# A change to a kernel

A Trainium2 kernel in raw Bass. Each change is traced through the code before it is run; then its result is given, and at the end why.

## The inputs

From the reference program:

~~~python
D_MODEL = 1024
BATCH = 1
SEQ = 512
DEPTH = 1
DEC_BATCH = 8
DEC_SEQ = 1
PAST_LEN = 4096
PAGE_SIZE = 128
PLE_DIM = 256
N_HEADS = 16
QK_NOPE = 64
QK_ROPE = 32
V_HEAD = 64
Q_LORA = 384
KV_LORA = 256
ROPE_THETA = 10000.0
ATTN_SCALE = (QK_NOPE + QK_ROPE) ** -0.5
Q_BLOCK = 128
C_CONV = 512
CONV_WIDTH = 31
CONV_STATE = CONV_WIDTH - 1
N_GROUPS = 4
EXPERTS_PER_GROUP = 8
N_EXPERTS = N_GROUPS * EXPERTS_PER_GROUP
TOP_K = 2
D_EXPERT = 256
MOE_BLOCK = 128
DN_ALPHA = (2 * DEPTH) ** 0.25
DN_BETA = (8 * DEPTH) ** -0.25
LN_EPS = 1e-5
RMS_EPS = 1e-6
NEG_INF = -1e30
OFF_KV = Q_LORA
OFF_KR = OFF_KV + KV_LORA
OFF_CONV = OFF_KR + QK_ROPE
OFF_GA = OFF_CONV + 2 * C_CONV
OFF_GB = OFF_GA + D_MODEL
D_IN = OFF_GB + D_MODEL
IN_OFFSETS = (OFF_KV, OFF_KR, OFF_CONV, OFF_GA, OFF_GB)
kernel_name = "hybrid_conv_mla_hiermoe_deepnorm_step"
~~~

## The kernel

This version passes the check below. Parts that the changes do not touch are left out, as marked.

~~~python
from contextlib import ExitStack
import numpy as np
import concourse.bass as bass
from concourse import mybir
F32 = mybir.dt.float32
I32 = mybir.dt.int32
U32 = mybir.dt.uint32
ALU = mybir.AluOpType
ACT = mybir.ActivationFunctionType
AX = mybir.AxisListType
P = 128
D = 1024
NPR = 512
NS = 8
T = NPR + NS
TH = T // 2
KD = D // P
QL, KVL, ROPE, NOPE, VH = 384, 256, 32, 64, 64
KQ, KKV = QL // P, KVL // P
KR = (KVL + ROPE) // 3
HEADS = 16
PAIRS = HEADS // 2
CC = 512
KC = CC // P
CW = 31
NA = KKV + 1 + KQ + 2 * KC
B_CKV, B_KR, B_CQ, B_CA, B_CB = 0, KKV, KKV + 1, KKV + 1 + KQ, KKV + 1 + KQ + KC
PAIRW = 2 * KQ * P + 2 * KKV * P + 2 * KVL
PAGE, NPAGES = 128, 32
NPOOL = 5 * NS * NPAGES // 4
NEXP, NGRP, EPG, DE = 32, 4, 8, 256
CAP = 64
EPAIRS = NEXP // 2
OVB = 2 * T // CAP
SLOTS = (NEXP + OVB) * CAP
EW = KD * 2 * DE + 2 * D
TILES = 5
ROWS = [P, P, P, P, NS]
N_NRM, LN_STEPS, RND, FD = 10, 10, 13, 8
CONV_STEPS = KC * CW
N_INI = 6
R_EXP, R_EXP2, R_RANK, R_SLOT, R_STEPS = 12, 19, 29, 51, 57
H_X2, H_PLE, H_STEPS, HA_STEPS = 10, 11, 14, 6
SCALE = float((NOPE + ROPE) ** -0.5)
ALPHA = float(2.0 ** 0.25)
LN_EPS, RMS_EPS = 1e-5, 1e-6
BIG = 3.0e38
NEG = -1e30
CI, C1, CU, CM = 0, 128, 256, 384
CTHR = CM + 512
CGID = CTHR + 8
CEID = CGID + 32
CEB = CEID + 32
CM8 = CEB + 32
CTOK = CM8 + 16
CVAL = CTOK + 5
CBLK = CVAL + 5
CSEL = CBLK + 16
NCON = CSEL + 32
VQG, VKG, VBD, VLG, VLB, VDW = 0, 3, 5, 9, 13, 17
NVEC = VDW + KC * CW
A_MIX = 0
A_OT = 4160
A_XT = 8320
A_HT = 12480
A_SIGB = A_HT + B_CA * T
A_EXT = A_HT + NA * T
A_EXS = A_EXT + KC * (CW - 1 + NPR)
A_ACC = A_EXS + KC * NS * CW
A_TMP = A_ACC + KC * T + 80
A_PAIR = A_TMP + 3 * T + 8
A_QT = A_PAIR + 2 * PAIRW
A_KT = A_QT + 4 * T
A_V = A_KT + 4 * NPR
A_P = A_V + 2 * NPR
A_PT = A_P + 2 * 1280
A_KRING = A_PT + 2 * 2048
A_RQ = A_KRING + 2 * 3072
A_SML = A_RQ + T
A_END1 = A_SML + 2053
A_RC = A_PT + 80
A_RS = A_RC + T
A_ERING = A_PAIR
A_SG = A_ERING + 2 * 20 * P
A_S = A_SG + T
A_WUV = A_S + 4104
A_PC = A_WUV + 2048
A_PTS = A_PC + 512
A_OLAT = A_PTS + 512
A_OLT = A_OLAT + 256
A_WO = A_OLT + 512
A_WBIG = A_EXT
A_RT = A_WBIG + 8192
A_X1 = A_RT + 2048
A_LN = A_X1 + TILES * D
A_RW = A_LN + 2048
A_X1T = A_RW + 288
A_W0 = A_X1T + 1024
A_W1 = A_OT
A_XG = A_MIX
A_XGT = A_XG + 2048
A_HS = A_XGT + 1024
A_HTS = A_HS + 512
assert A_HTS + 256 <= A_OT
A_Y = A_W1 + 2 * EW
A_PLT = A_Y + 2048
assert A_PLT + 2 * T <= A_EXT
A_ROWS = A_LN
A_WPP = A_W1
A_PG = A_X1T
A_F = A_W0
ARENA = max(A_END1, A_W0 + 2 * EW)
def decoder_layer(nc, a, o):
    ctx = ExitStack()
    with ctx:
        def sb(name, shape, dt=F32):
            return ctx.enter_context(nc.sbuf_tensor(name, shape, dt))
        def sem(name):
            return ctx.enter_context(nc.semaphore(name))
        arena = sb("arena", [P, ARENA])
        ps = ctx.enter_context(nc.psum_tensor("ps", [P, 8, 512], F32))
        def at(off, n):
            return arena[:, off:off + n]
# ... lines 124 to 126 left out
        eps = sb("eps", [P, 2])
        ident, ones, utri, maskw = con[:, CI:CI + P], con[:, C1:C1 + P], con[:, CU:CU + P], con[:, CM:CM + 512]
# ... lines 129 to 141 left out
        def take(n):
            small[0] += n
            return at(small[0] - n, n)
# ... lines 145 to 157 left out
        POFF = [0, 128, 384, 768]
# ... lines 159 to 162 left out
        def sqc(c):
            return at(A_S + c * T, T)
# ... lines 165 to 171 left out
        S = at(A_S, 4104)
# ... lines 173 to 188 left out
        wpp = at(A_WPP, 2 * D).rearrange("p (k n) -> p k n", k=2)
        x1 = at(A_X1, TILES * D).rearrange("p (t n) -> p t n", t=TILES)
        lnr = at(A_LN, 2 * D).rearrange("p (t n) -> p t n", t=2)
        rw = at(A_RW, KD * 36).rearrange("p (k n) -> p k n", k=KD)
        x1T = at(A_X1T, KD * P).rearrange("p (k n) -> p k n", k=KD)
        plT = at(A_PLT, 2 * T).rearrange("p (k t) -> p k t", k=2)
        bst = sb("bst", [P, 2, 6])
        mv = sb("mv", [P, 2])
        rstd = sb("rstd", [P, 2])
        rt = [A_RT]
        def route(n, dt=F32):
            rt[0] += n
            v = at(rt[0] - n, n)
            return v if dt == F32 else v.bitcast(dt)
        def by_tile(n, dt=F32):
            return route(TILES * n, dt).rearrange("p (t n) -> p t n", t=TILES)
        L = by_tile(40)
        gv, gi, ev, ei = by_tile(8), by_tile(8, U32), by_tile(8), by_tile(8, U32)
        gf = route(TILES)
# ... lines 208 to 214 left out
        gates = sb("gates", [P, 2, TILES])
# ... lines 216 to 222 left out
        wx = [at(A_W0, 2 * EW).rearrange("p (x n) -> p x n", x=2), at(A_W1, 2 * EW).rearrange("p (x n) -> p x n", x=2)]
        xg = at(A_XG, 2 * D).rearrange("p (s n) -> p s n", s=2)
        xgT = at(A_XGT, KD * P).rearrange("p (k n) -> p k n", k=KD)
        sgE = at(A_HS, 256)
        hs = at(A_HS + 256, 256)
        htT = at(A_HTS, 256).rearrange("p (c n) -> p c n", c=2)
        yb = at(A_Y, 2 * D).rearrange("p (s n) -> p s n", s=2)
        ln2r = at(A_ROWS, 2 * D).rearrange("p (t n) -> p t n", t=2)
        pgr = at(A_PG, D)
        fb = at(A_F, 10 * D).rearrange("p (s n) -> p s n", s=10)
        fbT = at(A_F + 9 * D, D).rearrange("p (k n) -> p k n", k=KD)
        zeros = at(A_MIX, D)
        x1d = nc.dram_tensor("x1_scratch", (T, D), F32, kind="Internal").ap()
        ybd = nc.dram_tensor("y_scratch", (SLOTS, D), F32, kind="Internal").ap()
        tokd = nc.dram_tensor("token_of_slot", (SLOTS, 1), F32, kind="Internal").ap()
        s_con = sem("s_con")
        s_x = sem("s_x")
        s_w1 = [sem("s_w1a"), sem("s_w1b")]
        s_ini = sem("s_ini")
# ... lines 242 to 307 left out
        s_yz = sem("s_yz")
        s_tk = sem("s_tk")
        s_tl = sem("s_tl")
        s_out = sem("s_out")
        s_wx = [[sem("s_w00"), sem("s_w01")], [sem("s_w10"), sem("s_w11")]]
        s_plw = sem("s_plw")
        s_plg = sem("s_plg")
        s_gt = [[sem("s_gt00"), sem("s_gt01")], [sem("s_gt10"), sem("s_gt11")]]
        s_h = sem("s_h")
        s_hd = sem("s_hd")
        s_hsc = sem("s_hsc")
        s_yo = [sem("s_yoa"), sem("s_yob")]
        s_own = sem("s_own")
        class Moe:
            def __init__(self, n):
                self.ic = sem(n + "ic")
                self.xg = [sem(n + "xga"), sem(n + "xgb")]
                self.xt = sem(n + "xt")
                self.xa = sem(n + "xa")
                self.xd = sem(n + "xd")
# ... lines 328 to 338 left out
        def kpage(s, j):
            return kring[0:KR, s, j * 3 * P:(j + 1) * 3 * P]
        def vpage(s, j):
            return kring[:, s, j * KVL:(j + 1) * KVL]
        def overflow(eng, blocks, body):
            with eng.Fori(0, OVB // 4) as i:
                for s in range(2):
                    with eng.If(blocks > 4 * i + 2 * s):
                        body(EPAIRS + 2 * i + s, s, EPAIRS // 2 + i)
        block = ctx.enter_context(nc.Block())
        @block.sync
        def _(sp):
# ... lines 351 to 384 left out
            def k_pages(r, g, s):
                sp.load(numbers, pages[0:1, bass.ds(8 * (16 * r + g), 4)])
                for j in range(4):
                    pg = sp.snap(numbers[j], min_val=0, max_val=NPOOL - 1)
                    sp.dma_start(kpage(s, j), a["kT"][bass.ds(pg, 1)].rearrange("a p n -> (a p) n")).then_inc(s_k[s], 16)
            def v_pages(r, g, s):
                sp.load(numbers, pages[0:1, bass.ds(8 * (16 * r + g), 4)])
                for j in range(4):
                    pg = sp.snap(numbers[j], min_val=0, max_val=NPOOL - 1)
                    sp.dma_start(vpage(s, j), a["vc"][bass.ds(pg, 1)].rearrange("a p n -> (a p) n")).then_inc(s_k[s], 16)
# ... lines 395 to 430 left out
            sp.wait_ge(s_mt, KD)
            sp.dma_start(x1[:, 0:4], a["x"][0:NPR].rearrange("(t p) n -> p t n", p=P)).then_inc(s_wb, 16)
            sp.dma_start(x1[0:NS, 4], a["x"][NPR:T]).then_inc(s_wb, 16)
            sp.dma_start(lnr[:], a["lnrows"][:, 0:2]).then_inc(s_wb, 16)
            for x in range(2):
# ... lines 436 to 438 left out
            for t in range(TILES):
                sp.wait_ge(s_fd, FD * (t + 1))
                sp.dma_start(x1d[t * P:t * P + ROWS[t]], x1[0:ROWS[t], t]).then_inc(s_x1, 16)
            sp.wait_ge(s_f, TILES)
            sp.dma_start(wbig[:], a["w_plg"]).then_inc(s_plg, 16)
            sp.dma_start(plT[:], a["plT"]).then_inc(s_plw, 16)
            sp.dma_start(ln2r[:], a["lnrows"][:, 2:4]).then_inc(s_plw, 16)
            sp.wait_ge(s_r, R_STEPS)
            sp.dma_start(pgr[:], a["lnrows"][:, 4]).then_inc(s_plw, 16)
            with sp.Fori(1, EPAIRS // 2) as i:
                for s in range(2):
# ... lines 450 to 455 left out
            def weights(p, s, n):
                sp.wait_ge(moe.y, p - 1)
                sp.sem_inc(s_own, 1)
                for x in range(2):
                    e = sp.value_load(ovi[0:1, bass.ds(2 * (p - EPAIRS) + x, 1)], min_val=0, max_val=NEXP - 1)
                    sp.dma_start(wx[s][:, x], a["wexp"][bass.ds(e, 1)].rearrange("a p n -> (a p) n")
                                 ).then_inc(s_wx[s][x], 16)
            overflow(sp, blocks, weights)
            sp.wait_ge(s_ovr, 1)
            sp.dma_start(wpp[:], a["w_plp"]).then_inc(s_plw, 16)
            for t in range(TILES):
                sp.wait_ge(s_hd, H_STEPS * (t + 1))
                sp.dma_start(o["y"][t * P:t * P + ROWS[t]], fb[0:ROWS[t], 6 + t % 2]).then_inc(s_yo[t % 2], 16)
            sp.wait_ge(s_yo[0], 48)
            sp.wait_ge(s_yo[1], 32)
            sp.wait_ge(s_out, 64)
        @block.tensor
        def _(pe):
            mm = nc.tensor.matmul
            tr = nc.tensor.transpose
            pe.wait_ge(s_x, 32)
            def a_block(b, s, n):
                pe.wait_ge(s_w1[s], 16 * n)
                if not (isinstance(b, int) and b < 2):
                    pe.wait_ge(s_ht, b - 1)
                for k in range(KD):
                    for h in range(2):
                        x = mm(ps[:, 2 * s + h, 0:TH], w1[:, s, k], xT[:, k, h * TH:(h + 1) * TH],
                               start=(k == 0), stop=(k == KD - 1))
                x.then_inc(s_ha, 1)
# ... lines 486 to 502 left out
            WQ, WK, WV, WL = 0, 2 * KQ * P, 2 * KQ * P + KKV * P, 2 * KQ * P + 2 * KKV * P
# ... lines 504 to 519 left out
            def gen_kv(p, s):
                pe.wait_ge(s_ga, 4 * p + 1)
                pe.wait_ge(s_gd, 6 * p + 2)
                for c in range(KKV):
                    mm(ps[:, 0, :], pw[:, s, WK + c * P:WK + (c + 1) * P], hT[:, B_CKV + c, 0:NPR],
                       start=(c == 0), stop=(c == KKV - 1))
                for j in range(4):
                    for c in range(KKV):
                        y = mm(ps[:, 1, j * P:(j + 1) * P], hT[:, B_CKV + c, j * P:(j + 1) * P],
                               pw[:, s, WV + c * P:WV + (c + 1) * P], start=(c == 0), stop=(c == KKV - 1))
                y.then_inc(s_g, 1)
            def gen_lat(p, s):
                pe.wait_ge(s_ga, 4 * p + 4)
                pe.wait_ge(s_gd, 6 * p + 5)
                for x in range(2):
                    for c in range(KKV):
                        y = mm(ps[:, 0, (2 * x + c) * NS:(2 * x + c + 1) * NS],
                               pw[0:64, s, WL + x * KVL + c * P:WL + x * KVL + (c + 1) * P],
                               qT[0:64, s, x, NPR:T], start=True, stop=True)
                y.then_inc(s_g, 1)
# ... lines 540 to 572 left out
            def values(p, s):
                pe.wait_ge(s_ta, 4 * (p + 1))
                pe.wait_ge(s_td, 4 * (p + 1))
                for j in range(4):
                    for x in range(2):
                        y = mm(ps[64 * x:64 * x + 64, 7, j * P:NPR], vv[:, s, j, 64 * x:64 * x + 64],
                               pT[:, x, j, j * P:NPR], start=(j == 0), stop=(j == 3))
                y.then_inc(s_o, 1)
# ... lines 581 to 658 left out
            def k_new(r):
                pe.wait_ge(s_ske, 1 + 17 * r + 15)
                for bb in range(4):
                    for c in range(3):
                        y = mm(ps[32 * bb:32 * bb + 32, 4, 0:1], qcur[:, c, bb], knew[:, c, bb:bb + 1],
                               start=(c == 0), stop=(c == 2))
                y.then_inc(s_sk, 1)
            def v_new(r):
                pe.wait_ge(s_rnd, RND * r + 11)
                pe.wait_ge(s_pte, 1 + 18 * r)
                tr(ps[0:NS, 6, 0:P], pnm[:, :], ident).then_inc(s_pt, 1)
                pe.wait_ge(s_pte, 1 + 18 * r + 1)
                pe.wait_ge(s_on, 1 + r)
                pe.sem_inc(s_own, 1)
                for bb in range(4):
                    y = mm(ps[32 * bb:32 * bb + 32, 7, 0:KVL], pnT[:, 32 * bb:32 * bb + 32], ckvs[:, :],
                           start=True, stop=False)
                y.then_inc(s_ov, 1)
            def v_turn(r, g):
                s = g % 2
                pe.wait_ge(s_pcx, 17 * r + g + 2)
                if g == 0:
                    pe.wait_ge(s_ske, 1 + 17 * r + 17)
                elif g >= 2:
                    pe.wait_ge(s_pte, 1 + 18 * r + g)
                for u in range(2):
                    y = tr(ps[:, 4 + s, u * P:(u + 1) * P], pc[:, s, u * P:(u + 1) * P], ident)
                y.then_inc(s_pt, 1)
# ... lines 687 to 699 left out
            def o_turn(r):
                pe.wait_ge(s_on, 1 + r + 1)
                for c in range(KKV):
                    y = tr(ps[:, 6, c * P:(c + 1) * P], olat[:, c * P:(c + 1) * P], ident)
                y.then_inc(s_pt, 1)
# ... lines 705 to 736 left out
            def b_block(j, s, n):
                pe.wait_ge(s_wo[s], 16 * n)
                if isinstance(j, int) and j < 2:
                    pe.wait_ge(s_da, 1 + 16)
                    pe.wait_ge(s_dd, 1 + 8)
                else:
                    pe.wait_ge(s_bt, j - 1)
                for k in range(KD):
                    for h in range(2):
                        y = mm(ps[:, 2 * s + h, 0:TH], wo[:, s, k], oT[:, k, h * TH:(h + 1) * TH],
                               start=(k == 0), stop=(k == KD - 1))
                y.then_inc(s_b, 1)
# ... lines 749 to 784 left out
            mm(ps[:, 7, 0:TILES * 32], ones, pf[:, 0:TILES].rearrange("p t e -> p (t e)"), start=False, stop=True)
            mm(ps[:, 7, 256:288], ones, pf[:, TILES], start=True, stop=True).then_inc(s_rp, 1)
            pe.wait_ge(s_tl, 16)
            tr(ps[:, 6, 0:SLOTS // P], tokrow[:, :], ident[0:SLOTS // P, 0:SLOTS // P]).then_inc(s_rp, 1)
            def experts(m, p, xslot, n):
                w = wx[xslot]
                pe.wait_ge(m.xg[xslot], 16 * n)
                if not (isinstance(p, int) and p == 0):
                    pe.wait_ge(m.xa, p)
                    pe.wait_ge(m.xd, p)
                for k in range(KD):
                    y = tr(ps[:, k // 4, (k % 4) * P:(k % 4 + 1) * P], xg[:, xslot, k * P:(k + 1) * P], ident)
                y.then_inc(m.xt, 1)
                pe.wait_ge(m.xa, p + 1)
                pe.wait_ge(m.xd, p + 1)
                pe.wait_ge(s_wx[xslot][0], 16 * n)
                pe.wait_ge(s_wx[xslot][1], 16 * n)
                for k in range(KD):
                    for x in range(2):
                        y = mm(ps[64 * x:64 * x + 64, 2, :], xgT[:, k, 64 * x:64 * x + 64],
                               w[:, x, k * 512:(k + 1) * 512], start=(k == 0), stop=(k == KD - 1))
                y.then_inc(m.h, 1)
                pe.wait_ge(m.hs, p + 1)
                for c in range(2):
                    y = tr(ps[:, 4, c * P:(c + 1) * P], hs[:, c * P:(c + 1) * P], ident)
                y.then_inc(m.ht, 1)
                pe.wait_ge(m.he, p + 1)
                if not (isinstance(p, int) and p == 0):
                    pe.wait_ge(m.ya, p)
                    pe.wait_ge(m.yd, p)
                for c in range(2):
                    for h in range(2):
                        for x in range(2):
                            o0 = KD * 512 + c * D + h * 512
                            y = mm(ps[64 * x:64 * x + 64, 6 + h, :], htT[:, c, 64 * x:64 * x + 64],
                                   w[:, x, o0:o0 + 512], start=(c == 0), stop=(c == 1))
                y.then_inc(m.y, 1)
            pe.wait_ge(s_r, R_STEPS)
            for s in range(2):
                experts(moe, s, s, 1)
            with pe.Fori(1, EPAIRS // 2) as i:
                for s in range(2):
                    experts(moe, 2 * i + s, s, i + 1)
            blocks = pe.value_load(ovi[0:1, 16:17], min_val=0, max_val=OVB)
            overflow(pe, blocks, lambda p, s, n: experts(moe, p, s, n + 1))
            pe.wait_ge(s_ovr, 1)
            for t in range(TILES):
                n = ROWS[t]
                if t == 0:
                    pe.wait_ge(s_plw, 64)
                    pe.wait_ge(s_plg, 16)
                else:
                    pe.wait_ge(s_hd, H_STEPS * (t - 1) + H_PLE)
                for k in range(2):
                    for h in range(2):
                        mm(ps[0:n, 2 + h, :], plT[:, k, t * P:t * P + n], wpp[:, k, h * 512:(h + 1) * 512],
                           start=(k == 0), stop=(k == 1))
                pe.wait_ge(s_hd, H_STEPS * t + H_X2)
                for k in range(KD):
                    y = tr(ps[:, 4 + k // 4, (k % 4) * P:(k % 4) * P + n], fb[0:n, 4, k * P:(k + 1) * P], ident[0:n, 0:n])
                y.then_inc(s_h, 1)
                pe.wait_ge(s_hsc, HA_STEPS * t + 3)
                for k in range(KD):
                    for h in range(2):
                        y = mm(ps[0:n, h, :], fbT[:, k, 0:n], wbig[:, k, h * 512:(h + 1) * 512],
                               start=(k == 0), stop=(k == KD - 1))
                y.then_inc(s_h, 1)
        @block.scalar
        def _(act):
            av = nc.scalar.activation
            for b in range(2):
                act.wait_ge(s_ha, b + 1)
                av(hTh[:, b], ps[:, 2 * b:2 * b + 2, 0:TH], ACT.Copy).then_inc(s_ht, 1)
            with act.Fori(1, NA // 2) as i:
                for s in range(2):
                    act.wait_ge(s_ha, 2 * i + s + 1)
                    av(hTh[:, bass.ds(2 * i + s, 1)].rearrange("p a h t -> p (a h) t"), ps[:, 2 * s:2 * s + 2, 0:TH],
                       ACT.Copy).then_inc(s_ht, 1)
            act.wait_ge(s_ht, NA)
            av(tmp[64:128, 0], hT[0:64, B_KR], ACT.Copy).then_inc(s_kro, 1)
            act.wait_ge(s_ini, N_INI)
            act.wait_ge(s_ss, 1)
            av(tmph[:, 1], ps[:, 4:6, 0:TH], ACT.Sqrt, bias=eps[:, 0:1], scale=1.0 / KVL).then_inc(s_rt, 1)
            act.wait_ge(s_ss, 2)
            av(tmph[:, 2], ps[:, 6:8, 0:TH], ACT.Sqrt, bias=eps[:, 0:1], scale=1.0 / QL).then_inc(s_rt, 1)
            for c in range(KC):
                av(hT[:, B_CB + c], hT[:, B_CB + c], ACT.Sigmoid).then_inc(s_u, 1)
            def out_q(p, s, x):
                act.wait_ge(s_g, 4 * p + 1 + 2 * x)
                av(qTh[0:64, s, x], ps[0:64, 0:2, 0:TH], ACT.Copy).then_inc(s_ga, 1)
            def out_k(p, s):
                act.wait_ge(s_g, 4 * p + 2)
                for x in range(2):
                    av(kT[0:64, s, x], ps[64 * x:64 * x + 64, 0, :], ACT.Copy).then_inc(s_ga, 1)
            def soft(p, x):
                hh = 2 * p + x
                for n, i in enumerate((0, 2, 1, 3)):
                    act.wait_ge(s_mx, 4 * hh + n + 1)
                    nc.scalar.mul(nb[:, x, i:i + 1], mx[:, x, i:i + 1], -SCALE).then_inc(s_nb, 1)
                    act.wait_ge(s_nb, 4 * hh + n + 1)
                    q = prob[:, x, POFF[i]:POFF[i] + (i + 1) * P]
                    av(q, q, ACT.Exp, bias=nb[:, x, i:i + 1], scale=SCALE, accum_out=rs[:, x, i:i + 1]).then_inc(s_ex, 1)
            def out_p(p, x):
                hh = 2 * p + x
                if not (isinstance(p, int) and p == 0):
                    act.wait_ge(s_o, p)
                for n, (bank, i) in enumerate(((7, 1), (6, 3))):
                    act.wait_ge(s_tp, 3 * hh + n + 2)
                    av(pT[:, x, 0:i + 1, i * P:(i + 1) * P], ps[:, bank, 0:(i + 1) * P].rearrange("p (j q) -> p j q", q=P),
                       ACT.Copy).then_inc(s_ta, 1)
            def out_o(p):
                act.wait_ge(s_o, p + 1)
                dst = oT[:, p, 0:NPR] if isinstance(p, int) else \
                    oT[:, bass.ds(p, 1), 0:NPR].rearrange("p a t -> p (a t)")
                av(dst, ps[:, 7, :], ACT.Copy).then_inc(s_ot, 1)
            def pair(p, s, first=False, last=False):
                q = 1 - s
# ... lines 902 to 926 left out
            for c in range(KC):
                act.wait_ge(s_ln, 2 + c)
                av(sqc(c), aT[:, c], ACT.Square).then_inc(s_sqc, 1)
            act.wait_ge(s_cm, 2)
            av(tmph[:, 1], ps[:, 4:6, 0:TH], ACT.Sqrt, bias=eps[:, 1:2], scale=1.0 / CC).then_inc(s_sqc, 1)
# ... lines 932 to 940 left out
            def gate(r, jj, u):
                act.wait_ge(s_d, 4 + 12 * r + 3 * jj + u + 1)
                if u == 0:
                    act.wait_ge(s_dd, 1 + 4 * r + jj)
                    av(sgh, ps[:, 0:2, 0:TH], ACT.Sigmoid).then_inc(s_da, 1)
                else:
                    av(sigBh[:, bass.ds(4 * r + jj, 1)].rearrange("p a h t -> p (a h) t"), ps[:, 0:2, 0:TH],
                       ACT.Sigmoid).then_inc(s_da, 1)
            def next_block(s, j):
                act.dma_start(er[:, s], a["wgate"][j].rearrange("a p k m -> (a p) k m")
                              ).then_inc(s_er[s], 16)
            with act.Fori(0, 2) as r:
                for half in range(2):
                    for q in range(6):
# ... lines 955 to 966 left out
                        for g in range(lo, hi):
                            if half == 0:
                                act.wait_ge(s_sk, 17 * r + g + 1)
                                av(S[:, g * 256:(g + 1) * 256], ps[:, 4 + g % 2, 0:256], ACT.Copy).then_inc(s_ske, 1)
                            else:
                                if g == 0:
                                    act.wait_ge(s_rnd, RND * r + 10)
                                    av(rsum[:, 16:17], S[:, 4096:4097], ACT.Exp, bias=sm[:, 1:2],
                                       scale=SCALE).then_inc(s_pcx, 1)
                                if g >= 2:
                                    act.wait_ge(s_pt, 18 * r + g)
                                av(pc[:, g % 2], S[:, g * 256:(g + 1) * 256], ACT.Exp, bias=sm[:, 1:2], scale=SCALE,
                                   accum_out=rsum[:, g:g + 1]).then_inc(s_pcx, 1)
                    if half == 0:
                        act.wait_ge(s_sk, 17 * r + 17)
                        av(S[:, 4096:4097], ps[:, 4, 0:1], ACT.Copy).then_inc(s_ske, 1)
            act.wait_ge(s_os, 1)
            av(oT[:, :, NPR:T], ps[:, 4, 0:PAIRS * NS].rearrange("p (k b) -> p k b", k=PAIRS), ACT.Copy).then_inc(s_ose, 1)
            def x1_out(t):
                n = ROWS[t]
                act.wait_ge(s_fx, t + 1)
                if t >= 1:
                    act.wait_ge(s_fl, t)
                for h in range(2):
                    av(x1T[:, 4 * h:4 * h + 4, 0:n], ps[:, 4 + h, :].rearrange("p (k n) -> p k n", k=4)[:, :, 0:n],
                       ACT.Copy).then_inc(s_fe, 1)
            for t in range(TILES):
                act.wait_ge(s_fd, FD * t + 4)
                av(rstd[0:ROWS[t], 0:1], mv[0:ROWS[t], 1:2], ACT.Sqrt, bias=eps[0:ROWS[t], 1:2]).then_inc(s_fa, 1)
                if t >= 1:
                    x1_out(t - 1)
# ... lines 998 to 1002 left out
            def experts(m, p, xs, n):
                act.wait_ge(m.xt, p + 1)
                av(xgT[:, 0:4], ps[:, 0, :].rearrange("p (k n) -> p k n", k=4), ACT.Copy).then_inc(m.xa, 1)
                act.wait_ge(m.h, p + 1)
                av(sgE, ps[:, 2, 0:DE], ACT.Silu).then_inc(m.sg, 1)
                act.wait_ge(m.y, p + 1)
                if not (isinstance(n, int) and n == 0):
                    act.wait_ge(m.yw[xs], 16 * n)
                av(yb[:, xs, 0:512], ps[:, 6, :], ACT.Copy).then_inc(m.ya, 1)
                act.wait_ge(m.ya, p + 1)
                act.wait_ge(m.yd, p + 1)
                rows = ybd[p * P:(p + 1) * P] if isinstance(p, int) else ybd[bass.ds(p * P, P)]
                act.dma_start(rows, yb[:, xs]).then_inc(m.yw[xs], 16)
# ... lines 1016 to 1022 left out
            blocks = act.value_load(ovi[0:1, 16:17], min_val=0, max_val=OVB)
            def extra(p, s, n):
                experts(moe, p, s, n)
                act.wait_ge(moe.yw[s], 16 * n + 16)
                act.sem_inc(s_own, 1)
            overflow(act, blocks, extra)
            act.wait_ge(moe.yw[0], 16 * EPAIRS // 2)
            act.wait_ge(moe.yw[1], 16 * EPAIRS // 2)
            act.sem_inc(s_ovr, 1)
            for t in range(TILES):
                n = ROWS[t]
                act.wait_ge(s_hd, H_STEPS * t + 6)
                av(rstd[0:n, 0:1], mv[0:n, 1:2], ACT.Sqrt, bias=eps[0:n, 1:2]).then_inc(s_hsc, 1)
                act.wait_ge(s_h, 2 * t + 1)
                for h in range(2):
                    av(fbT[:, 4 * h:4 * h + 4, 0:n], ps[:, 4 + h, :].rearrange("p (k n) -> p k n", k=4)[:, :, 0:n],
                       ACT.Copy).then_inc(s_hsc, 1)
                act.wait_ge(s_h, 2 * t + 2)
                av(fb[0:n, 5], ps[0:n, 0:2, :].rearrange("p h n -> p (h n)"), ACT.Sigmoid).then_inc(s_hsc, 1)
                act.wait_ge(s_hd, H_STEPS * t + H_PLE)
                av(fb[0:n, 8], fb[0:n, 5], ACT.Square, accum_out=rstd[0:n, 0:1]).then_inc(s_hsc, 1)
                act.wait_ge(s_hsc, HA_STEPS * t + 5)
                av(rstd[0:n, 1:2], rstd[0:n, 0:1], ACT.Sqrt, bias=eps[0:n, 0:1], scale=1.0 / D).then_inc(s_hsc, 1)
        @block.vector
        def _(dve):
            v = nc.vector
            v.memset(zeros, 0.0).then_inc(s_ini, 1)
            v.memset(eps[:, 0:1], RMS_EPS).then_inc(s_ini, 1)
            v.memset(eps[:, 1:2], LN_EPS).then_inc(s_ini, 1)
            v.memset(ext[:, :, 0:CW - 1], 0.0).then_inc(s_ini, 1)
            v.memset(qlat, 0.0).then_inc(s_ini, 1)
            v.memset(qrs, 0.0).then_inc(s_ini, 1)
# ... lines 1055 to 1065 left out
            dve.wait_ge(s_nrm, 2)
            v.tensor_tensor(kr, kr, tmp[64:128, 0], ALU.add).then_inc(s_nrm, 1)
            dve.wait_ge(s_rt, 1)
            v.reciprocal(tmp[:, 1], tmp[:, 1]).then_inc(s_nrm, 1)
            dve.wait_ge(s_nrm, 4)
            for c in range(KKV):
# ... lines 1072 to 1074 left out
            dve.wait_ge(s_rt, 2)
            v.reciprocal(tmp[:, 2], tmp[:, 2]).then_inc(s_nrm, 1)
            dve.wait_ge(s_nrm, 7)
            for c in range(KQ):
# ... lines 1079 to 1081 left out
            def glu():
                for c in range(KC):
                    dve.wait_ge(s_u, c + 1)
                    v.tensor_tensor(ext[:, c, CW - 1:CW - 1 + NPR], hT[:, B_CA + c, 0:NPR], hT[:, B_CB + c, 0:NPR],
                                    ALU.mult).then_inc(s_gl, 1)
                    v.tensor_tensor(exs[:, c, :, CW - 1], hT[:, B_CA + c, NPR:T], hT[:, B_CB + c, NPR:T],
                                    ALU.mult).then_inc(s_gl, 1)
            def conv_s():
                e3 = exw.rearrange("p (b w) -> p b w", b=NS)
                for c in range(KC):
                    w = vec[:, VDW + c * CW:VDW + (c + 1) * CW].unsqueeze(1).to_broadcast([P, NS, CW])
                    dve.wait_ge(s_gl, 2 * c + 2)
                    v.tensor_tensor(e3, exs[:, c], w, ALU.mult).then_inc(s_sc, 1)
                    dve.wait_ge(s_sc, 3 * c + 1)
                    v.tensor_reduce(aT[:, c, NPR:T], e3, AX.X, ALU.add).then_inc(s_sc, 1)
                    dve.wait_ge(s_sc, 3 * c + 2)
                    v.tensor_scalar(aT[:, c, NPR:T], aT[:, c, NPR:T], vec[:, VBD + c:VBD + c + 1], None,
                                    ALU.add).then_inc(s_sc, 1)
            def out_q(p, s, x):
                dve.wait_ge(s_g, 4 * p + 1 + 2 * x)
                v.tensor_tensor(qTh[64:128, s, x], ps[64:128, 0:2, 0:TH],
                                rq[64:128].rearrange("p (h t) -> p h t", h=2), ALU.mult).then_inc(s_gd, 1)
                dve.wait_ge(s_gd, 6 * p + 1 + 3 * x)
                dst = qrr[64:128, :, 2 * p + x] if isinstance(p, int) else \
                    qrr[64:128, :, bass.ds(2 * p + x, 1)].rearrange("p b a -> p (b a)")
                v.tensor_copy(dst, qT[64:128, s, x, NPR:T]).then_inc(s_gd, 1)
            def out_v(p, s):
                dve.wait_ge(s_g, 4 * p + 2)
                v.tensor_copy(vf[:, s], ps[:, 1, :]).then_inc(s_gd, 1)
            def out_lat(p):
                dve.wait_ge(s_g, 4 * p + 4)
                for x in range(2):
                    sl = slice(2 * p + x, 2 * p + x + 1) if isinstance(p, int) else bass.ds(2 * p + x, 1)
                    y = v.tensor_copy(qlat[:, :, :, sl].rearrange("p c b a -> p c (b a)"),
                                      ps[:, 0, 16 * x:16 * x + 16].rearrange("p (c b) -> p c b", b=NS))
                y.then_inc(s_gd, 1)
            def masks(p, x):
                hh = 2 * p + x
                if not (isinstance(p, int) and p == 0):
                    dve.wait_ge(s_tp, 3 * (hh - 1))
                for n, i in enumerate((0, 2, 1, 3)):
                    dve.wait_ge(s_s, 3 * hh + (1, 1, 2, 3)[n])
                    dve.sem_inc(s_own, 1)
                    bank, c0 = (2, 3, 2, 4)[i], P if i == 2 else 0
                    w = (i + 1) * P
                    v.tensor_tensor_reduce(prob[:, x, POFF[i]:POFF[i] + w], ps[:, bank, c0:c0 + w], maskw[:, 512 - w:512],
                                           1.0, -BIG, ALU.add, ALU.max, mx[:, x, i:i + 1]).then_inc(s_mx, 1)
            def scale(p, x):
                hh = 2 * p + x
                for n, i in enumerate((0, 2, 1, 3)):
                    dve.wait_ge(s_ex, 4 * hh + n + 1)
                    v.reciprocal(rr[:, x, i:i + 1], rs[:, x, i:i + 1]).then_inc(s_rc, 1)
                    dve.wait_ge(s_rc, 4 * hh + n + 1)
                    q = prob[:, x, POFF[i]:POFF[i] + (i + 1) * P]
                    v.tensor_scalar(q, q, rr[:, x, i:i + 1], None, ALU.mult).then_inc(s_pr, 1)
            def out_p(p, x):
                hh = 2 * p + x
                if not (isinstance(p, int) and p == 0):
                    dve.wait_ge(s_o, p)
                dve.wait_ge(s_tp, 3 * hh + 1)
                for i in (0, 2):
                    c0 = P if i == 2 else 0
                    v.tensor_copy(pT[:, x, 0:i + 1, i * P:(i + 1) * P],
                                  ps[:, 5, c0:c0 + (i + 1) * P].rearrange("p (j q) -> p j q", q=P)).then_inc(s_td, 1)
# ... lines 1146 to 1214 left out
            def gated(r, jj):
                dve.wait_ge(s_d, 4 + 12 * r + 3 * jj + 2)
                dve.wait_ge(s_da, 1 + 8 * r + 2 * jj + 1)
                v.tensor_tensor(mixh[:, bass.ds(4 * r + jj, 1)].rearrange("p a h t -> p (a h) t"),
                                ps[:, 2:4, 0:TH], sgh, ALU.mult).then_inc(s_dd, 1)
# ... lines 1220 to 1255 left out
            def b_block(j, s):
                dve.wait_ge(s_b, j + 1)
                sl = slice(j, j + 1) if isinstance(j, int) else bass.ds(j, 1)
                if not (isinstance(j, int) and j == 0):
                    dve.wait_ge(s_mt, j)
                v.tensor_tensor(sgh, ps[:, 2 * s:2 * s + 2, 0:TH],
                                sigBh[:, sl].rearrange("p a h t -> p (a h) t"), ALU.mult).then_inc(s_bt, 1)
                dve.wait_ge(s_bt, j + 1)
                m = mixT[:, sl].rearrange("p a t -> p (a t)")
                v.tensor_tensor(m, m, sg, ALU.add).then_inc(s_mt, 1)
# ... lines 1266 to 1270 left out
            def norm(n, x, stats_sem, base, root_sem, root_n, g, b):
                for hh in range(2):
                    v.bn_stats(bst[0:n, hh], x[:, hh * 512:(hh + 1) * 512]).then_inc(stats_sem, 1)
                dve.wait_ge(stats_sem, base + 2)
                v.bn_aggr(mv[0:n], bst[0:n].rearrange("p h s -> p (h s)")).then_inc(stats_sem, 1)
                dve.wait_ge(root_sem, root_n)
                v.reciprocal(rstd[0:n, 1:2], rstd[0:n, 0:1]).then_inc(stats_sem, 1)
                dve.wait_ge(stats_sem, base + 4)
                v.tensor_scalar(x, x, mv[0:n, 0:1], rstd[0:n, 1:2], ALU.subtract, ALU.mult).then_inc(stats_sem, 1)
                dve.wait_ge(stats_sem, base + 5)
                v.tensor_tensor(x, x, g[0:n], ALU.mult).then_inc(stats_sem, 1)
                dve.wait_ge(stats_sem, base + 6)
                v.tensor_tensor(x, x, b[0:n], ALU.add).then_inc(stats_sem, 1)
            def logits(t):
                n = ROWS[t]
                dve.wait_ge(s_fl, t + 1)
                v.tensor_copy(L[0:n, t, 0:4], ps[0:n, 6, 0:4]).then_inc(s_r, 1)
                v.tensor_copy(L[0:n, t, 8:40], ps[0:n, 6, 4:36]).then_inc(s_r, 1)
# ... lines 1289 to 1308 left out
            def step(ins):
                ins.then_inc(s_r, 1)
                count[0] += 1
                dve.wait_ge(s_r, count[0])
            dve.wait_ge(s_r, count[0])
            def b3(x, n):
                return x.unsqueeze(2).to_broadcast([P, TILES, n])
            def cb(off, n):
                return con[:, off:off + n].unsqueeze(1).to_broadcast([P, TILES, n])
# ... lines 1318 to 1380 left out
            def experts(m, p, xs, n):
                dve.wait_ge(m.xt, p + 1)
                v.tensor_copy(xgT[:, 4:8], ps[:, 1, :].rearrange("p (k n) -> p k n", k=4)).then_inc(m.xd, 1)
                dve.wait_ge(m.sg, p + 1)
                v.tensor_tensor(hs, ps[:, 2, DE:2 * DE], sgE, ALU.mult).then_inc(m.hs, 1)
                dve.wait_ge(m.ht, p + 1)
                v.tensor_copy(htT, ps[:, 4, 0:256].rearrange("p (c n) -> p c n", c=2)).then_inc(m.he, 1)
                dve.wait_ge(m.y, p + 1)
                if not (isinstance(n, int) and n == 0):
                    dve.wait_ge(m.yw[xs], 16 * n)
                v.tensor_copy(yb[:, xs, 512:1024], ps[:, 7, :]).then_inc(m.yd, 1)
            for s in range(2):
                experts(moe, s, s, 0)
            with dve.Fori(1, EPAIRS // 2) as i:
                for s in range(2):
                    experts(moe, 2 * i + s, s, i)
            blocks = dve.value_load(ovi[0:1, 16:17], min_val=0, max_val=OVB)
            overflow(dve, blocks, lambda p, s, n: experts(moe, p, s, n))
            dve.wait_ge(s_plw, 64)
            for t in range(TILES):
                n, b = ROWS[t], H_STEPS * t
                dve.wait_ge(s_gt[t % 2][0], 16 * (t // 2 + 1))
                v.tensor_scalar(fb[0:n, t % 2], fb[0:n, t % 2], gates[0:n, 0, t:t + 1], None, ALU.mult).then_inc(s_hd, 1)
                dve.wait_ge(s_hd, b + 1)
                dve.wait_ge(s_gt[t % 2][1], 16 * (t // 2 + 1))
                v.scalar_tensor_tensor(out=fb[0:n, 8], in0=fb[0:n, 2 + t % 2], scalar=gates[0:n, 1, t:t + 1],
                                       in1=fb[0:n, t % 2], op0=ALU.mult, op1=ALU.add).then_inc(s_hd, 1)
                dve.wait_ge(s_hd, b + 2)
                x = fb[0:n, 4]
                v.scalar_tensor_tensor(out=x, in0=x1[0:n, t], scalar=ALPHA, in1=fb[0:n, 8], op0=ALU.mult,
                                       op1=ALU.add).then_inc(s_hd, 1)
                dve.wait_ge(s_hd, b + 3)
                norm(n, x, s_hd, b + 3, s_hsc, HA_STEPS * t + 1, ln2r[:, 0], ln2r[:, 1])
                dve.wait_ge(s_hsc, HA_STEPS * t + 4)
                v.tensor_tensor(fb[0:n, 5], fb[0:n, 5], ps[0:n, 2:4, :].rearrange("p h n -> p (h n)"),
                                ALU.mult).then_inc(s_hd, 1)
                dve.wait_ge(s_hsc, HA_STEPS * t + 6)
                v.reciprocal(rstd[0:n, 1:2], rstd[0:n, 1:2]).then_inc(s_hd, 1)
                dve.wait_ge(s_hd, b + 12)
                if t >= 2:
                    dve.wait_ge(s_yo[t % 2], 16 * (t // 2))
                y = fb[0:n, 6 + t % 2]
                v.scalar_tensor_tensor(out=y, in0=fb[0:n, 5], scalar=rstd[0:n, 1:2], in1=pgr[0:n], op0=ALU.mult,
                                       op1=ALU.mult).then_inc(s_hd, 1)
                dve.wait_ge(s_hd, b + 13)
                v.tensor_tensor(y, y, x, ALU.add).then_inc(s_hd, 1)
        @block.gpsimd
        def _(pool):
            gp = nc.gpsimd
            pool.wait_ge(s_nrm, 3)
            for s in range(2):
                for x in range(2):
                    gp.tensor_copy(kT[64:128, s, x], hT[64:128, B_KR, 0:NPR]).then_inc(s_kf, 1)
            numbers = [pool.alloc_register(f"pool_page{j}") for j in range(4)]
            def k_pages(r, g, s):
                pool.load(numbers, pages[0:1, bass.ds(8 * (16 * r + g) + 4, 4)])
                for j in range(4):
                    pg = pool.snap(numbers[j], min_val=0, max_val=NPOOL - 1)
                    pool.dma_start(kpage(s, 4 + j), a["kT"][bass.ds(pg, 1)].rearrange("a p n -> (a p) n")
                                   ).then_inc(s_kp[s], 16)
            def v_pages(r, g, s):
                pool.load(numbers, pages[0:1, bass.ds(8 * (16 * r + g) + 4, 4)])
                for j in range(4):
                    pg = pool.snap(numbers[j], min_val=0, max_val=NPOOL - 1)
                    pool.dma_start(vpage(s, 4 + j), a["vc"][bass.ds(pg, 1)].rearrange("a p n -> (a p) n")
                                   ).then_inc(s_kp[s], 16)
# ... lines 1447 to 1469 left out
            for t in range(TILES):
                n = ROWS[t]
                for k in range(2):
                    gp.indirect_dma_start(tokd, bass.IndirectOffsetOnAxis(ap=slotu[0:n, k, t:t + 1], axis=0),
                                         con[0:n, CTOK + t:CTOK + t + 1], None).then_inc(s_tk, 16)
            pool.wait_ge(s_tk, 32 * TILES)
            pool.wait_ge(s_r, R_SLOT + 2)
# ... lines 1477 to 1479 left out
            def gather(m, p, xs):
                sl = slice(p, p + 1) if isinstance(p, int) else bass.ds(p, 1)
                if not (isinstance(p, int) and p < 2):
                    pool.wait_ge(m.xt, p - 1)
                gp.tensor_copy(idc[:, xs:xs + 1], idx[:, sl]).then_inc(m.ic, 1)
                pool.wait_ge(m.ic, p + 1)
                pool.sem_inc(s_own, 1)
                gp.indirect_dma_start(xg[:, xs], None, x1d, bass.IndirectOffsetOnAxis(ap=idc[:, xs:xs + 1], axis=0)
                                      ).then_inc(m.xg[xs], 16)
            for s in range(2):
                gather(moe, s, s)
            with pool.Fori(1, EPAIRS // 2) as i:
                for s in range(2):
                    gather(moe, 2 * i + s, s)
            blocks = pool.value_load(ovi[0:1, 16:17], min_val=0, max_val=OVB)
            overflow(pool, blocks, lambda p, s, n: gather(moe, p, s))
            pool.wait_ge(s_ovr, 1)
            for t in range(TILES):
                n = ROWS[t]
                if t >= 2:
                    pool.wait_ge(s_hd, H_STEPS * (t - 2) + 2)
                for k in range(2):
                    gp.indirect_dma_start(fb[0:n, 2 * k + t % 2], None, ybd,
                                         bass.IndirectOffsetOnAxis(ap=slotu[0:n, k, t:t + 1], axis=0)
                                         ).then_inc(s_gt[t % 2][k], 16)
def constants():
    con = np.zeros((P, NCON), np.float32)
    q = np.arange(P)
    con[:, CI:CI + P] = np.eye(P)
    con[:, C1:C1 + P] = 1.0
# ... lines 1510 to 1534 left out
def chunks(w, p=P):
    return w.reshape(-1, p, w.shape[-1]).transpose(1, 0, 2)
# ... lines 1537 to 1544 left out
    def blocks(w):
        return chunks(w).reshape(P, -1, w.shape[1] // P, P).transpose(2, 0, 1, 3)
# ... lines 1547 to 1551 left out
    def by_pair(w):
        return w.reshape(KKV, P, PAIRS, 2 * w.shape[-1]).transpose(2, 1, 0, 3).reshape(PAIRS, P, -1)
# ... lines 1554 to 1556 left out
    gates = np.concatenate([blocks(w_in[:, o_ga:o_ga + D]), blocks(i["w_pw2"][0]), blocks(w_in[:, o_ga + D:])], 2)
# ... lines 1558 to 1581 left out
OUTS = {"y": (T, D), "ckv": (P, KKV, T), "krope": (ROPE, T), "conv_p": (P, KC, CW - 1), "conv_s": (P, KC, NS, CW)}
def kernel(**inputs):
# ... lines 1584 to 1587 left out
    a = {n: nc.dram_tensor(f"in_{n}", v.shape, mybir.dt.from_np(v.dtype), kind="ExternalInput").ap()
         for n, v in arrays.items()}
    o = {n: nc.dram_tensor(f"out_{n}", s, F32, kind="ExternalOutput").ap() for n, s in OUTS.items()}
# ... lines 1591 to 1601 left out
~~~

## The check

Each version is built for the chip and then run in the instruction-level simulator with its race detector on. The run must end, and the outputs must be finite and agree with the reference within bounds. A version can fail by a data race, a semaphore race, a deadlock, NaN or inf, wrong values, a read of memory that it has not written, or a refusal by the build. The simulator fills memory that was never written with NaN and refuses most reads of bytes that still belong to an earlier tile.

## Change 1, to the kernel above

~~~diff
--- before.py
+++ after.py
@@ -40,7 +40,7 @@
 CONV_STEPS = KC * CW
 N_INI = 6
 R_EXP, R_EXP2, R_RANK, R_SLOT, R_STEPS = 12, 19, 29, 51, 57
-H_X2, H_PLE, H_STEPS, HA_STEPS = 10, 11, 14, 6
+HF_STEPS, HB_STEPS = 10, 4
 SCALE = float((NOPE + ROPE) ** -0.5)
 ALPHA = float(2.0 ** 0.25)
 LN_EPS, RMS_EPS = 1e-5, 1e-6
@@ -104,7 +104,7 @@
 assert A_HTS + 256 <= A_OT
 A_Y = A_W1 + 2 * EW
 A_PLT = A_Y + 2048
-assert A_PLT + 2 * T <= A_EXT
+assert A_PLT + 2 * T <= A_EXT and 12 * D <= 2 * EW
 A_ROWS = A_LN
 A_WPP = A_W1
 A_PG = A_X1T
@@ -195,6 +195,7 @@
         bst = sb("bst", [P, 2, 6])
         mv = sb("mv", [P, 2])
         rstd = sb("rstd", [P, 2])
+        rms = sb("rms", [P, 2])
         rt = [A_RT]
         def route(n, dt=F32):
             rt[0] += n
@@ -229,7 +230,8 @@
         yb = at(A_Y, 2 * D).rearrange("p (s n) -> p s n", s=2)
         ln2r = at(A_ROWS, 2 * D).rearrange("p (t n) -> p t n", t=2)
         pgr = at(A_PG, D)
-        fb = at(A_F, 10 * D).rearrange("p (s n) -> p s n", s=10)
+        fb = at(A_F, 12 * D).rearrange("p (s n) -> p s n", s=12)
+        FX = (4, 10)
         fbT = at(A_F + 9 * D, D).rearrange("p (k n) -> p k n", k=KD)
         zeros = at(A_MIX, D)
         x1d = nc.dram_tensor("x1_scratch", (T, D), F32, kind="Internal").ap()
@@ -314,8 +316,12 @@
         s_plg = sem("s_plg")
         s_gt = [[sem("s_gt00"), sem("s_gt01")], [sem("s_gt10"), sem("s_gt11")]]
         s_h = sem("s_h")
-        s_hd = sem("s_hd")
-        s_hsc = sem("s_hsc")
+        s_hf = sem("s_hf")
+        s_hr = sem("s_hr")
+        s_hc = sem("s_hc")
+        s_hg = sem("s_hg")
+        s_hs = sem("s_hs")
+        s_hb = sem("s_hb")
         s_yo = [sem("s_yoa"), sem("s_yob")]
         s_own = sem("s_own")
         class Moe:
@@ -464,7 +470,7 @@
             sp.wait_ge(s_ovr, 1)
             sp.dma_start(wpp[:], a["w_plp"]).then_inc(s_plw, 16)
             for t in range(TILES):
-                sp.wait_ge(s_hd, H_STEPS * (t + 1))
+                sp.wait_ge(s_hb, HB_STEPS * (t + 1))
                 sp.dma_start(o["y"][t * P:t * P + ROWS[t]], fb[0:ROWS[t], 6 + t % 2]).then_inc(s_yo[t % 2], 16)
             sp.wait_ge(s_yo[0], 48)
             sp.wait_ge(s_yo[1], 32)
@@ -828,22 +834,26 @@
             blocks = pe.value_load(ovi[0:1, 16:17], min_val=0, max_val=OVB)
             overflow(pe, blocks, lambda p, s, n: experts(moe, p, s, n + 1))
             pe.wait_ge(s_ovr, 1)
+            pe.wait_ge(s_plw, 64)
+            pe.wait_ge(s_plg, 16)
             for t in range(TILES):
-                n = ROWS[t]
-                if t == 0:
-                    pe.wait_ge(s_plw, 64)
-                    pe.wait_ge(s_plg, 16)
-                else:
-                    pe.wait_ge(s_hd, H_STEPS * (t - 1) + H_PLE)
+                n, b = ROWS[t], 2 + 4 * (t % 2)
+                if t >= 2:
+                    pe.wait_ge(s_hb, HB_STEPS * (t - 2) + 1)
                 for k in range(2):
                     for h in range(2):
-                        mm(ps[0:n, 2 + h, :], plT[:, k, t * P:t * P + n], wpp[:, k, h * 512:(h + 1) * 512],
+                        mm(ps[0:n, b + h, :], plT[:, k, t * P:t * P + n], wpp[:, k, h * 512:(h + 1) * 512],
                            start=(k == 0), stop=(k == 1))
-                pe.wait_ge(s_hd, H_STEPS * t + H_X2)
+                pe.wait_ge(s_hf, HF_STEPS * (t + 1))
+                if t >= 1:
+                    pe.wait_ge(s_hc, 2 * t)
                 for k in range(KD):
-                    y = tr(ps[:, 4 + k // 4, (k % 4) * P:(k % 4) * P + n], fb[0:n, 4, k * P:(k + 1) * P], ident[0:n, 0:n])
+                    y = tr(ps[:, 4 + k // 4, (k % 4) * P:(k % 4) * P + n], fb[0:n, FX[t % 2], k * P:(k + 1) * P],
+                           ident[0:n, 0:n])
                 y.then_inc(s_h, 1)
-                pe.wait_ge(s_hsc, HA_STEPS * t + 3)
+                pe.wait_ge(s_hc, 2 * (t + 1))
+                if t >= 1:
+                    pe.wait_ge(s_hg, t)
                 for k in range(KD):
                     for h in range(2):
                         y = mm(ps[0:n, h, :], fbT[:, k, 0:n], wbig[:, k, h * 512:(h + 1) * 512],
@@ -1029,20 +1039,32 @@
             act.wait_ge(moe.yw[0], 16 * EPAIRS // 2)
             act.wait_ge(moe.yw[1], 16 * EPAIRS // 2)
             act.sem_inc(s_ovr, 1)
-            for t in range(TILES):
+            def front(t):
                 n = ROWS[t]
-                act.wait_ge(s_hd, H_STEPS * t + 6)
-                av(rstd[0:n, 0:1], mv[0:n, 1:2], ACT.Sqrt, bias=eps[0:n, 1:2]).then_inc(s_hsc, 1)
+                act.wait_ge(s_hf, HF_STEPS * t + 6)
+                av(rstd[0:n, 0:1], mv[0:n, 1:2], ACT.Sqrt, bias=eps[0:n, 1:2]).then_inc(s_hr, 1)
+            def turned(t):
+                n = ROWS[t]
                 act.wait_ge(s_h, 2 * t + 1)
                 for h in range(2):
                     av(fbT[:, 4 * h:4 * h + 4, 0:n], ps[:, 4 + h, :].rearrange("p (k n) -> p k n", k=4)[:, :, 0:n],
-                       ACT.Copy).then_inc(s_hsc, 1)
+                       ACT.Copy).then_inc(s_hc, 1)
+            front(0)
+            turned(0)
+            for t in range(TILES):
+                n = ROWS[t]
+                if t + 1 < TILES:
+                    front(t + 1)
                 act.wait_ge(s_h, 2 * t + 2)
-                av(fb[0:n, 5], ps[0:n, 0:2, :].rearrange("p h n -> p (h n)"), ACT.Sigmoid).then_inc(s_hsc, 1)
-                act.wait_ge(s_hd, H_STEPS * t + H_PLE)
-                av(fb[0:n, 8], fb[0:n, 5], ACT.Square, accum_out=rstd[0:n, 0:1]).then_inc(s_hsc, 1)
-                act.wait_ge(s_hsc, HA_STEPS * t + 5)
-                av(rstd[0:n, 1:2], rstd[0:n, 0:1], ACT.Sqrt, bias=eps[0:n, 0:1], scale=1.0 / D).then_inc(s_hsc, 1)
+                if t >= 1:
+                    act.wait_ge(s_hb, HB_STEPS * (t - 1) + 3)
+                av(fb[0:n, 5], ps[0:n, 0:2, :].rearrange("p h n -> p (h n)"), ACT.Sigmoid).then_inc(s_hg, 1)
+                if t + 1 < TILES:
+                    turned(t + 1)
+                act.wait_ge(s_hb, HB_STEPS * t + 1)
+                av(fb[0:n, 8], fb[0:n, 5], ACT.Square, accum_out=rms[0:n, 0:1]).then_inc(s_hs, 1)
+                act.wait_ge(s_hs, 2 * t + 1)
+                av(rms[0:n, 1:2], rms[0:n, 0:1], ACT.Sqrt, bias=eps[0:n, 0:1], scale=1.0 / D).then_inc(s_hs, 1)
         @block.vector
         def _(dve):
             v = nc.vector
@@ -1397,33 +1419,39 @@
             blocks = dve.value_load(ovi[0:1, 16:17], min_val=0, max_val=OVB)
             overflow(dve, blocks, lambda p, s, n: experts(moe, p, s, n))
             dve.wait_ge(s_plw, 64)
+            def front(t):
+                n, b = ROWS[t], HF_STEPS * t
+                dve.wait_ge(s_gt[t % 2][0], 16 * (t // 2 + 1))
+                v.tensor_scalar(fb[0:n, t % 2], fb[0:n, t % 2], gates[0:n, 0, t:t + 1], None, ALU.mult).then_inc(s_hf, 1)
+                dve.wait_ge(s_hf, b + 1)
+                dve.wait_ge(s_gt[t % 2][1], 16 * (t // 2 + 1))
+                v.scalar_tensor_tensor(out=fb[0:n, 11], in0=fb[0:n, 2 + t % 2], scalar=gates[0:n, 1, t:t + 1],
+                                       in1=fb[0:n, t % 2], op0=ALU.mult, op1=ALU.add).then_inc(s_hf, 1)
+                dve.wait_ge(s_hf, b + 2)
+                x = fb[0:n, FX[t % 2]]
+                v.scalar_tensor_tensor(out=x, in0=x1[0:n, t], scalar=ALPHA, in1=fb[0:n, 11], op0=ALU.mult,
+                                       op1=ALU.add).then_inc(s_hf, 1)
+                dve.wait_ge(s_hf, b + 3)
+                norm(n, x, s_hf, b + 3, s_hr, t + 1, ln2r[:, 0], ln2r[:, 1])
+            front(0)
             for t in range(TILES):
-                n, b = ROWS[t], H_STEPS * t
-                dve.wait_ge(s_gt[t % 2][0], 16 * (t // 2 + 1))
-                v.tensor_scalar(fb[0:n, t % 2], fb[0:n, t % 2], gates[0:n, 0, t:t + 1], None, ALU.mult).then_inc(s_hd, 1)
-                dve.wait_ge(s_hd, b + 1)
-                dve.wait_ge(s_gt[t % 2][1], 16 * (t // 2 + 1))
-                v.scalar_tensor_tensor(out=fb[0:n, 8], in0=fb[0:n, 2 + t % 2], scalar=gates[0:n, 1, t:t + 1],
-                                       in1=fb[0:n, t % 2], op0=ALU.mult, op1=ALU.add).then_inc(s_hd, 1)
-                dve.wait_ge(s_hd, b + 2)
-                x = fb[0:n, 4]
-                v.scalar_tensor_tensor(out=x, in0=x1[0:n, t], scalar=ALPHA, in1=fb[0:n, 8], op0=ALU.mult,
-                                       op1=ALU.add).then_inc(s_hd, 1)
-                dve.wait_ge(s_hd, b + 3)
-                norm(n, x, s_hd, b + 3, s_hsc, HA_STEPS * t + 1, ln2r[:, 0], ln2r[:, 1])
-                dve.wait_ge(s_hsc, HA_STEPS * t + 4)
-                v.tensor_tensor(fb[0:n, 5], fb[0:n, 5], ps[0:n, 2:4, :].rearrange("p h n -> p (h n)"),
-                                ALU.mult).then_inc(s_hd, 1)
-                dve.wait_ge(s_hsc, HA_STEPS * t + 6)
-                v.reciprocal(rstd[0:n, 1:2], rstd[0:n, 1:2]).then_inc(s_hd, 1)
-                dve.wait_ge(s_hd, b + 12)
+                if t + 1 < TILES:
+                    front(t + 1)
+                n, b = ROWS[t], HB_STEPS * t
+                dve.wait_ge(s_hg, t + 1)
+                p0 = 2 + 4 * (t % 2)
+                v.tensor_tensor(fb[0:n, 5], fb[0:n, 5], ps[0:n, p0:p0 + 2, :].rearrange("p h n -> p (h n)"),
+                                ALU.mult).then_inc(s_hb, 1)
+                dve.wait_ge(s_hs, 2 * t + 2)
+                v.reciprocal(rms[0:n, 1:2], rms[0:n, 1:2]).then_inc(s_hb, 1)
+                dve.wait_ge(s_hb, b + 2)
                 if t >= 2:
                     dve.wait_ge(s_yo[t % 2], 16 * (t // 2))
                 y = fb[0:n, 6 + t % 2]
-                v.scalar_tensor_tensor(out=y, in0=fb[0:n, 5], scalar=rstd[0:n, 1:2], in1=pgr[0:n], op0=ALU.mult,
-                                       op1=ALU.mult).then_inc(s_hd, 1)
-                dve.wait_ge(s_hd, b + 13)
-                v.tensor_tensor(y, y, x, ALU.add).then_inc(s_hd, 1)
+                v.scalar_tensor_tensor(out=y, in0=fb[0:n, 5], scalar=rms[0:n, 1:2], in1=pgr[0:n], op0=ALU.mult,
+                                       op1=ALU.mult).then_inc(s_hb, 1)
+                dve.wait_ge(s_hb, b + 3)
+                v.tensor_tensor(y, y, fb[0:n, FX[t % 2]], ALU.add).then_inc(s_hb, 1)
         @block.gpsimd
         def _(pool):
             gp = nc.gpsimd
@@ -1497,7 +1525,7 @@
             for t in range(TILES):
                 n = ROWS[t]
                 if t >= 2:
-                    pool.wait_ge(s_hd, H_STEPS * (t - 2) + 2)
+                    pool.wait_ge(s_hf, HF_STEPS * (t - 2) + 2)
                 for k in range(2):
                     gp.indirect_dma_start(fb[0:n, 2 * k + t % 2], None, ybd,
                                          bass.IndirectOffsetOnAxis(ap=slotu[0:n, k, t:t + 1], axis=0)
~~~

### Trace

1. Hunks in order.
   - Constants: `H_*` and `HA_STEPS` become `HF_STEPS, HB_STEPS = 10, 4`.
   - The assert gains `12 * D <= 2 * EW`.
   - New `rms` [P,2].
   - `fb` grows from 10 to 12 slots, with `FX = (4, 10)`.
   - `s_hd, s_hsc` are replaced by `s_hf, s_hr, s_hc, s_hg, s_hs, s_hb`.
   - SP: the output DMA waits on `s_hb`.
   - PE: the first product alternates banks 2,3 and 6,7, transposes read `FX[t % 2]`, and waits change.
   - ACT: split into `front`, `turned`, sigmoid and square, with `front(t+1)` and `turned(t+1)` moved early.
   - DVE: `front(t+1)` runs before the back of t, with its temporary in slot 11.
   - Pool: the gather guard uses `s_hf`.

2. Space. EW = 8*512 + 2048 = 6144, so 2*EW = 12288 = 12*D and the assert holds with equality. A_W0 = 38480, so `fb` ends at 50768, which is ARENA (A_END1 = 50757). The arena does not grow. `rms` adds 8 bytes per partition; the total with the hidden tensors cannot be formed. Four more semaphores are added net; the hidden declarations prevent a total against the 256 the Trainium skill's overview gives.

3. Do slots 10 and 11 overwrite live weights? They cover the tail of `wx[0][:, 1]`, the second-product weights. ACT raises `s_ovr` after `moe.yw[0]` and `moe.yw[1]` reach 128, and each output DMA follows `act.wait_ge(m.y, p + 1)`. Overflow blocks additionally pass through `extra`'s own wait. Pool starts the gathers after `pool.wait_ge(s_ovr, 1)`, and DVE writes slot 11 only after `s_gt`. The weight reads are therefore finished, and the weight DMAs landed before PE used them.

4. Counts on DVE. `front` increments three times itself, and `norm` adds two stats, aggr, reciprocal, tensor_scalar, multiply and add: ten. With b = 10t, aggr gives b+6, which is what ACT awaits in `HF_STEPS * t + 6`; `norm` awaits `s_hr >= t+1`. The back increments four times: multiply 1, reciprocal 2, scalar_tensor_tensor 3, add 4. `b + 2` and `b + 3` with b = 4t match. SP's `HB_STEPS * (t + 1)` is 4, 8, 12, 16, 20, each after the add.

5. First trips.
   - DVE `front(0)` reaches s_hf 6, ACT gives s_hr 1, DVE reaches 10.
   - PE has banks 2,3 filled, transposes, s_h 1; ACT `turned(0)` makes s_hc 2; PE does the gate product, s_h 2.
   - DVE is meanwhile in `front(1)` and needs s_hr 2; ACT's iteration 0 runs `front(1)` before anything else, so s_hr 2 arrives and s_hf reaches 20.
   - ACT sees s_h 2, applies the sigmoid (s_hg 1), then `turned(1)` needs s_h 3. PE t=1 needs s_hf 20 and s_hc 2 for it, both met.
   - ACT then waits s_hb 1, which DVE gives after s_hg 1. Square and root give s_hs 2, and DVE finishes s_hb 4.

   No cycle here.

6. Middle trip, t=2. DVE `front(3)` needs `s_gt[1]` at 32; Pool issues that after s_hf 12, long past. ACT does `front(3)`, then needs s_h 6 and s_hb 7. PE t=2 needs s_hb 1, s_hf 30, s_hc 4, then s_hc 6 and s_hg 2. ACT made s_hc 6 in `turned(2)` during iteration 1. All are supplied by earlier work. DVE's y write waits `s_yo[0]` at 16, from SP after s_hb 4. At t=4 no new front exists; ACT waits s_h 10 and s_hb 15, DVE waits s_hg 5, s_hs 10 and `s_yo[0]` 32. SP ends with 48 and 32. The chain terminates.

7. PSUM. Are banks 6,7 free for t=1? Expert readers were ACT (`ya`) and DVE (`yd`), both awaited by ACT before the row DMA, hence before s_ovr. Banks 2,3 reused at t=2 wait s_hb 1, t=3 waits 5 for banks 6,7, and t=4 waits 9. Banks 4,5 reused at t wait `2 * t` of s_hc, both copies of t-1. Banks 0,1 wait `s_hg >= t`, the previous sigmoid. Each bank holds one group that starts with `start=(k == 0)`, so no other open group has its bits cleared. ACT reading 4,5 or 0,1 while DVE reads 2,3 or 6,7 shares no bank.

8. `fbT`. `turned(t+1)` overwrites it after `act.wait_ge(s_h, 2 * t + 2)`, the completion of the product that read it. PE's next product waits `2 * (t + 1)` of s_hc for both halves.

9. `fb` slot 5. Sigmoid t writes it; readers of t-1 are ACT's square and DVE's multiply and final product. The wait `HB_STEPS * (t - 1) + 3` is the final product, which itself followed s_hs 2t. The square waits s_hb 4t+1, after the in-place multiply.

10. `rms`. Column 0 is written by `accum_out` before the root reads it under `s_hs >= 2t+1`. Is a never-written accumulator location a hazard? The old code passed the same form a column holding the prior square root and got correct values, so the output overwrites. Column 1: the root at t+1 follows s_hb 4(t+1)+1, later than the product of t that read it. DVE's reciprocal waits s_hs 2t+2, and its reader waits b+2.

11. `mv` and `rstd` across fronts. ACT's read of `mv` for t precedes s_hr t+1, awaited by DVE before it proceeds to the next front's aggr. ACT's write of `rstd[:,0]` for t+1 follows s_hf 10(t+1)+6, later than the reciprocal of t at 10t+7. The old reuse of `rstd` for the RMS root is gone, so overlap of front and back does not collide there.

12. Is the x slot overwritten early? `front(t+1)` writes `FX[(t+1) % 2]`, last used by tile t-1. PE's transpose of t-1 precedes s_h 2t, which precedes s_hg t, awaited in DVE iteration t-1. The remaining reader is DVE's own final add of t-1, counted in s_hb, while `front(t+1)` waits only on s_hf and s_gt before its write to x. The front's first instruction is issued after that add, and `dve.wait_ge(s_hf, b + 1)` awaits its completion. VectorE is a strict FIFO by the Trainium skill's PSUM page. `out_lat` also counts two copies with one increment on the last. The intervening completed instruction puts the write to x behind the add.

13. Is x fresh when the last add reads it? For t<4, `front(t+1)` waits beyond 10(t+1), covering front t's last add. For t=4, `dve.wait_ge(s_hb, b + 2)` awaits later instructions, well past front(4). Slot 11 is read at step 3 of a front, awaited by `b + 3` before its next write. Slot 8 now belongs to ACT alone, with s_hs waits between uses.

14. Gathers. For t>=2, Pool awaits `HF_STEPS * (t - 2) + 2`, the instruction that read both gathered slots of that parity. Each `s_gt` semaphore has one DMA in flight at a time: t and t+2 are separated by that wait, t and t+1 use different semaphores.

15. Semaphore ownership: s_hf and s_hb are incremented by DVE only, s_hr, s_hc, s_hg, s_hs by ACT only, s_h by PE only. No wait can be met by another engine's increment. PE's hoisted waits, `s_plw` 64 and `s_plg` 16, match the four and one DMAs. Names in the hidden declaration lines might collide with the new ones; no printed line shows it.

16. Operands and last tile. n=8 uses t%2=0: banks 2,3, slot 4, `ident[0:8, 0:8]`. Two-source DVE operations have at most one PSUM input, and all start at partition 0. No Pool instruction touches PSUM.

17. Weighing: no fault was found. The riskiest new access is the DVE write of `FX[(t+1) % 2]` after the final add of t-1 on a different semaphore; `dve.wait_ge(s_hf, b + 1)` on a later instruction of the same FIFO closes it. The expectation is a pass, with residual risk in the hidden names and the detector's same-engine treatment.

Verdict before the run: it passes the check (chance of passing: 88 in 100).

### Result

The version passed the check.

## Why change 1 passed

A near version failed with a data race:

~~~text
RaceCondition: Single-core race (core 0)
READ(arena) without proper synchronization with prior op WRITE(arena) which is DVE instruction #811, but this READ is only synchronized with DVE instructions through #810.
Prior Instruction I-6212 : DVE TensorTensor wait:S[s_hf]>=9 out=[dt.float32@arena_set+42576:[[50768, 128], [1, 1024]]] in=[dt.float32@arena_set+42576:[[50768, 128], [1, 1024]], dt.float32@arena_set+36144:[[50768, 128], [1, 1024]]] op=AluOpType.add  update:S[s_hf]++1
[cut]
~~~

From that version to this one:

~~~diff
--- before.py
+++ after.py
@@ -41,5 +41,5 @@
 N_INI = 6
 R_EXP, R_EXP2, R_RANK, R_SLOT, R_STEPS = 12, 19, 29, 51, 57
-HF_STEPS, HB_STEPS = 9, 4
+HF_STEPS, HB_STEPS = 10, 4
 SCALE = float((NOPE + ROPE) ** -0.5)
 ALPHA = float(2.0 ** 0.25)
@@ -1058,5 +1058,5 @@
                 act.wait_ge(s_h, 2 * t + 2)
                 if t >= 1:
-                    act.wait_ge(s_hs, 2 * t)
+                    act.wait_ge(s_hb, HB_STEPS * (t - 1) + 3)
                 av(fb[0:n, 5], ps[0:n, 0:2, :].rearrange("p h n -> p (h n)"), ACT.Sigmoid).then_inc(s_hg, 1)
                 if t + 1 < TILES:
~~~

The front of each tile makes ten increments of `s_hf`: three in `front`, then seven in `norm` (two `bn_stats`, `bn_aggr`, reciprocal, subtract-and-scale, multiply, add). PE transposes `fb[0:n, FX[t % 2], ...]` after `pe.wait_ge(s_hf, HF_STEPS * (t + 1))`. With `HF_STEPS` 10 that wait covers the final add.

The near version had 9. The message names a DVE add that waits `s_hf>=9` (`base + 6` with base 3, tile 0) and writes 42576, which is 38480 + 4 * 1024, slot 4. Its second input, 36144, is `ln2r[:, 1]`. That add is the tenth increment, DVE #811; the reader was ordered only through #810, the ninth. The reader is likely PE's transpose of tile 0, since the message does not name it. The rule comes from the message and the code: with no drain between, a wait must reach, directly or through another engine, the producer's own increment or that of a later compute instruction on its engine.

The second differing hunk guards slot 5. `act.wait_ge(s_hb, HB_STEPS * (t - 1) + 3)` waits for DVE's product that reads `fb[0:n, 5]`. The near line `act.wait_ge(s_hs, 2 * t)` covered only ACT's own square and root, so the sigmoid could overwrite slot 5 under that read. No run shows this one (not run).

On a chip. No chip run of this version is shown, and a pass in the simulator leaves that open.

The trace in hindsight. The forecast was right. Step 4 decided it with the count of ten; step 5 applied it to PE at 10 and 20. Step 9 closed the slot 5 overwrite with the exact wait that the near version lacked.

Step 7 is false in "Each bank holds one group": banks 4 and 5 each receive four transposes per tile, eight over two banks. They do not accumulate, so its conclusion stands.

Step 17 ranked the `FX` slot rewrite riskiest; the near run puts a demonstrated break at the PE wait instead. Step 10 partly rested on the older kernel's result. Step 15's doubt about hidden names and step 2's about space and semaphores are settled for the build and simulator by the pass, as is step 12's same-engine order for the checker only.

To carry over. When a semaphore sequence is split into front and back parts, recount every increment, helper functions included, against the per-tile constant, and check that each cross-engine wait reaches the last writer. For a reused buffer, check that the overwriter waits on its last reader, not only on its own engine's progress.
